# A change to a kernel

A Trainium2 kernel in Tile. Each change is traced through the code before it is run; then its result is given, and at the end why.

## The inputs

From the reference program:

~~~python
D_MODEL = 1024
BATCH = 1
SEQ = 2048
DEPTH = 1
DEC_BATCH = 8
DEC_SEQ = 4
PAST_LEN = 16384
PAGE_SIZE = 128
N_META = 16
S5_WIDTH = D_MODEL // 2
S5_GROUP = 16
S5_GROUPS = S5_WIDTH // S5_GROUP
S5_STATE = 64
GDN_HEADS = 4
GDN_DK = 128
GDN_DV = 128
GDN_KW = GDN_HEADS * GDN_DK
GDN_VW = GDN_HEADS * GDN_DV
QKV_W = 2 * GDN_KW + GDN_VW
CONV_W = 4
CHUNK = 64
D_FF = ((8 * D_MODEL + 3 * 256 - 1) // (3 * 256)) * 256
IN_W = S5_WIDTH + QKV_W + GDN_VW + 2 * GDN_HEADS + 2 * D_MODEL
EPS = 1e-6
kernel_name = "hybrid_s5_gated_deltanet_step"
F32 = jnp.float32
~~~

The reference program's inputs, by name, type and shape:

~~~text
x_prompt: float32 [1, 2048, 1024]
x_sample: float32 [8, 4, 1024]
state_s5_re: float32 [1, 8, 32, 64]
state_s5_im: float32 [1, 8, 32, 64]
state_gdn: float32 [1, 8, 4, 128, 128]
state_conv: float32 [1, 8, 3, 1536]
meta_tokens: float32 [16, 1024]
norm_mix_pre: float32 [1, 1024]
norm_mix_post: float32 [1, 1024]
norm_ffn_pre: float32 [1, 1024]
norm_ffn_post: float32 [1, 1024]
w_in: float32 [1, 1024, 4616]
s5_A_re: float32 [1, 32, 64]
s5_A_im: float32 [1, 32, 64]
s5_B_re: float32 [1, 32, 64, 16]
s5_B_im: float32 [1, 32, 64, 16]
s5_C_re: float32 [1, 32, 16, 64]
s5_C_im: float32 [1, 32, 16, 64]
s5_log_dt: float32 [1, 32]
s5_D: float32 [1, 512]
w_s5_glu_a: float32 [1, 512, 1024]
w_s5_glu_b: float32 [1, 512, 1024]
gdn_conv_w: float32 [1, 4, 1536]
gdn_A_log: float32 [1, 4]
gdn_dt_bias: float32 [1, 4]
gdn_norm: float32 [1, 128]
w_gdn_out: float32 [1, 512, 1024]
w_out: float32 [1, 1024, 1024]
w_ffn_gate: float32 [1, 1024, 2816]
w_ffn_up: float32 [1, 1024, 2816]
w_ffn_down: float32 [1, 2816, 1024]
~~~

## The kernel

This version passes the check below. Parts that the changes do not touch are left out, as marked.

~~~python
import math
from contextlib import ExitStack
import concourse.bass as bass
import concourse.tile as tile
from concourse import mybir
F32 = mybir.dt.float32
F32R = mybir.dt.float32r
I32 = mybir.dt.int32
BF16 = mybir.dt.bfloat16
AF = mybir.ActivationFunctionType
OP = mybir.AluOpType
PSUM = bass.MemoryType.PSUM
P = 128
D = 1024
NM = 16
SEQ = 2048
NB = 4
BLK = SEQ // NB
NSQ = 8
TS = 4
SMP = NSQ * TS
H = 4
FF = 2816
IN_W = 4616
EPS = 1e-6
C_U, C_Q, C_K, C_V, C_Z, C_AB, C_G = 0, 512, 1024, 1536, 2048, 2560, 2568
NL = (NM + SEQ) // 8
UW = NL + 16
YW = NL + 8
SPC = 64
QW = SPC + SEQ
XW = SEQ + SMP
MAGIC = 12582912.0
# ... lines 34 to 36 left out
PW = 560
CW = 592
def ap_of(t, off, dims):
    return bass.AP(tensor=t.tensor, offset=t.offset + off, ap=[list(d) for d in dims])
class Trunk:
    def __init__(self, ctx, tc, io, upto=99):
        self.ctx, self.tc, self.nc, self.io = ctx, tc, tc.nc, io
        self.upto = upto
    def scratch(self, name, shape):
        if name in self.io:
            return self.io[name]
        t = self.tc.dram_tile(list(shape), F32, name=name)
        return t if isinstance(t, bass.AP) else t[tuple(slice(None) for _ in shape)]
    def pool(self, name, bufs, stack=None, **kw):
        return (stack or self.ctx).enter_context(self.tc.tile_pool(name=name, bufs=bufs, **kw))
    def c2(self, name):
        return self.cv.tile([P, CW], F32, tag="c2", bufs=self.nc2, name=name)
    def g2(self, name):
        return self.gd.tile([P, H, P], F32, tag="g2", bufs=8, name=name)
    def rsqrt(self, out, x, mul, add, tag):
        nc, v = self.nc, self.nc.vector
        shp = list(x.shape)
        xx = self.small.tile(shp, F32, tag=f"rsx{tag}", name="rsx")
        t = self.small.tile(shp, F32, tag=f"rst{tag}", name="rst")
        ii = self.small.tile(shp, I32, tag=f"rsi{tag}", name="rsi")
        y = self.small.tile(shp, F32, tag=f"rsy{tag}", name="rsy")
        v.tensor_scalar(xx, x, mul, add, op0=OP.mult, op1=OP.add)
# ... lines 64 to 70 left out
    def exp(self, out, x, tag):
        v = self.nc.vector
        shp = list(x.shape)
        n = self.small.tile(shp, F32, tag=f"exn{tag}", name="exn")
        r = self.small.tile(shp, F32, tag=f"exr{tag}", name="exr")
        e = self.small.tile(shp, I32, tag=f"exe{tag}", name="exe")
        v.tensor_scalar(r, x, -87.0, 88.0, op0=OP.max, op1=OP.min)
        v.tensor_scalar(n, r, LOG2E, MAGIC, op0=OP.mult, op1=OP.add)
# ... lines 79 to 87 left out
    def wload(self, parts, eng=0):
        nc = self.nc
        raw = self.wp.tile([P, 1024], F32, tag="wr", bufs=self.wraw, name="wr")
        hi = self.wp.tile([P, 1024], F32R, tag="wh", bufs=self.wbufs, name="wh")
        lo = self.wp.tile([P, 1024], F32R, tag="wl", bufs=self.wbufs, name="wl")
        n = 0
        for src, c0, c1, a in parts:
# ... lines 95 to 97 left out
            nc.sync.dma_start(dst, src)
            n = max(n, c1)
        nc.scalar.activation(hi[:, :n], raw[:, :n], AF.Copy)
        c = n * 11 // 32
        nc.gpsimd.tensor_sub(lo[:, :c], raw[:, :c], hi[:, :c].bitcast(F32))
        nc.vector.tensor_sub(lo[:, c:n], raw[:, c:n], hi[:, c:n].bitcast(F32))
        return hi, lo
    def wcols(self, w, c0, m, k=D):
        n = w.shape[1]
        kt = k // P
        return ap_of(w, c0, [[n, P], [P * n, kt], [1, m]])
    def mm3(self, ps, wh, wl, xh, xl, first, last):
        t = self.nc.tensor
        t.matmul(ps, wh, xh, start=first, stop=False)
        t.matmul(ps, wh, xl, start=False, stop=False)
        t.matmul(ps, wl, xh, start=False, stop=last)
    def constants(self):
        nc = self.nc
        c = self.const = self.pool("const", 1)
        self.small = self.pool("small", 2)
        self.g_mix = c.tile([P, 8], F32, name="g_mix")
        nc.sync.dma_start(self.g_mix, ap_of(self.io["norm_mix_pre"], 0, [[1, P], [P, 8]]))
        jp = c.tile([P, P], I32, name="jp")
        nc.gpsimd.iota(jp, pattern=[[1, P]], base=0, channel_multiplier=-1)
        self.ident = c.tile([P, P], F32, name="ident")
        nc.vector.tensor_scalar(self.ident, jp, 0.0, None, op0=OP.is_equal)
        self.triu = c.tile([P, P], F32, name="triu")
        nc.vector.tensor_scalar(self.triu, jp, 0.0, None, op0=OP.is_ge)
        self.mlo = c.tile([P, P], F32, name="mlo")
        nc.vector.tensor_scalar(self.mlo, jp, 0.0, None, op0=OP.is_lt)
        self.perm = c.tile([P, P], F32, name="perm")
        perm = self.small.tile([P, P], F32, tag="permn", bufs=1, name="permn")
        nc.vector.tensor_scalar(self.perm, jp, 64.0, None, op0=OP.is_equal)
        nc.vector.tensor_scalar(perm, jp, -64.0, None, op0=OP.is_equal)
        nc.vector.tensor_sub(self.perm, self.perm, perm)
        self.ones = c.tile([P, P], F32, name="ones")
        nc.vector.memset(self.ones, 1.0)
    def gains(self):
        nc, c = self.nc, self.const
        def col(name, n):
            t = c.tile([P, n], F32, name="c_" + name)
            a = self.io[name]
            nc.sync.dma_start(t, ap_of(a, 0, [[1, P], [P, n]]))
            return t
        self.g_ffn = col("norm_ffn_pre", 8)
        self.g_gdn = col("gdn_norm", 1)
        self.cw = c.tile([P, 4, 12], F32, name="cw")
        nc.sync.dma_start(self.cw, ap_of(self.io["gdn_conv_w"], 0, [[1, P], [1536, 4], [P, 12]]))
        self.alog = c.tile([P, H], F32, name="alog")
        nc.sync.dma_start(self.alog, ap_of(self.io["gdn_A_log"], 0, [[0, P], [1, H]]))
        self.dtb = c.tile([P, H], F32, name="dtb")
        nc.sync.dma_start(self.dtb, ap_of(self.io["gdn_dt_bias"], 0, [[0, P], [1, H]]))
        self.nea = c.tile([P, H], F32, name="nea")
        self.exp(self.nea, self.alog, "h")
        nc.vector.tensor_scalar(self.nea, self.nea, -1.0, None, op0=OP.mult)
    def load_tokens(self, b, meta):
        nc, io = self.nc, self.io
        xp, xs, mt = io["x_prompt"], io["x_sample"], io["meta_tokens"]
        for i in range(5 if b == 0 else 4):
            t = self.tm.tile([P, D], F32, tag="tm", name="xt")
# ... lines 158 to 172 left out
    def rstd_of(self, tiles, tag):
        nc = self.nc
        n = len(tiles)
        ss = self.small.tile([P, 5], F32, tag="ss" + tag, name="ss")
        rs = self.small.tile([P, 5], F32, tag="rs" + tag, name="rs")
        if any(r < P for _, r, _ in tiles):
            nc.vector.memset(ss, 1.0)
        for i, (t, r, _) in enumerate(tiles):
            j = self.c2("sq").bitcast(BF16)[:, :D]
            nc.scalar.activation(j[:r], t[:r], AF.Square, accum_out=ss[:r, i:i + 1])
        self.rsqrt(rs[:, :n], ss[:, :n], 1.0 / D, EPS, "5")
        return rs
    def to_features(self, tiles, gain, hi, lo, inplace):
# ... lines 186 to 188 left out
        for i, (t, r, c) in enumerate(tiles):
            y = t if inplace else self.tm.tile([P, D], F32, tag="tm", name="xn")
# ... lines 191 to 194 left out
        for k0 in range(0, 8, 2):
            ps = self.pt.tile([P, 2, 256], F32, tag="pt", name="pst")
# ... lines 197 to 206 left out
    def pairs(self, it):
        out = []
        for t in it:
            out.append(t)
            if len(out) == 2 or t[2] + t[1] >= BLK + SMP or (t[1] < P):
                yield out
                out = []
        if out:
            yield out
    def proj(self, ps, wh, wl, xh, xl, m, c0, c1, kts=8, koff=0, first=True, last=True):
        for i in range(kts):
            k = i
            a, b = wh[:, koff + i * m:koff + (i + 1) * m], wl[:, koff + i * m:koff + (i + 1) * m]
            self.mm3(ps, a, b, xh[k // 2][:, k % 2, c0:c1], xl[k // 2][:, k % 2, c0:c1],
                     first and i == 0, last and i == kts - 1)
    def p1_setup(self):
        nc, io = self.nc, self.io
        z = self.const.tile([P, 64], F32, name="zero")
        nc.vector.memset(z, 0.0)
        self.zero = z
        for m in range(4):
            for s, c in ((4, NL), (0, NL + 8)):
                nc.sync.dma_start(self.u_d[P * m:P * m + P, s:s + 4, c:c + 8],
                                  z[:, 0:32].rearrange("p (s n) -> p s n", s=4))
        for m in range(12):
            nc.sync.dma_start(ap_of(self.qkv_d, m * P * QW + NM, [[QW, P], [1, 16]]), z[:, 0:16])
        sts = []
        for i in range(2):
            st = self.tm.tile([P, D], F32, tag="tm", name="stc")[:24, :768]
            nc.sync.dma_start(st, io["state_conv"].rearrange("o b j w -> (o b j) w")[:, 768 * i:768 * i + 768])
            sts.append(st)
        self.stT = self.p1c.tile([P, 12, NSQ, 3], F32, name="stT")
        for m in range(12):
            ps = self.pt.tile([P, BLK], F32, tag="pt", name="pst")
            nc.tensor.transpose(ps[:, 0:24], sts[m // 6][:, m % 6 * P:(m % 6 + 1) * P], self.ident[:24, :24])
            nc.scalar.activation(self.stT[:, m].rearrange("p b j -> p (b j)"), ps[:, 0:24], AF.Copy)
        self.carry = [self.p1c.tile([P, 12, 3], F32, name=f"carry{i}") for i in range(2)]
        nc.vector.memset(self.carry[0], 0.0)
        self.cvo = self.p1c.tile([P, 12, 9, 3], F32, name="cvo")
    def colgroups(self, width):
        return [(0, width // 2), (width // 2, width)] if width > BLK else [(0, width)]
    def p1_u(self, b, m, xh, xl, w):
# ... lines 249 to 251 left out
        nn = 66 if b == 0 else 64
        ut = self.c2("ut").rearrange("p (s n) -> p s n", s=8)
        for c0, c1 in self.colgroups(width):
            ps = self.pm.tile([P, BLK], F32, tag="pm", name="psu")[:, :c1 - c0]
# ... lines 256 to 267 left out
    def p1_qkv(self, b, m, xh, xl, w_):
        nc = self.nc
        width = PW if b == 0 else BLK
        np_ = NM + BLK if b == 0 else BLK
        raw = self.c2("raw")
        nc.vector.tensor_copy(raw[:, 0:3], self.carry[b % 2][:, m])
        rs = None
        if b == 0:
            rs = self.small.tile([P, NSQ, 7], F32, tag="raws", bufs=2, name="raws")
            nc.vector.tensor_copy(rs[:, :, 0:3], self.stT[:, m])
        for c0, c1 in self.colgroups(width):
            ps = self.pm.tile([P, BLK], F32, tag="pm", name="psq")[:, :c1 - c0]
            self.proj(ps, *w_, xh, xl, P, c0, c1)
            e = min(c1, np_)
            nc.scalar.activation(raw[:, 3 + c0:3 + e], ps[:, :e - c0], AF.Copy)
            if e < c1:
                nc.scalar.activation(rs[:, :, 3:7], ps[:, e - c0:].rearrange("p (b t) -> p b t", t=4), AF.Copy)
        if b < NB - 1:
            nc.vector.tensor_copy(self.carry[(b + 1) % 2][:, m], raw[:, np_:np_ + 3])
        else:
            nc.vector.tensor_copy(self.cvo[:, m, 0], raw[:, np_:np_ + 3])
        y = self.c2("cy")
        t = self.c2("ct")
        w = [self.cw[:, j, m:m + 1] for j in range(4)]
        yp = y[:, :np_]
        nc.vector.tensor_scalar(yp, raw[:, 0:np_], w[0], None, op0=OP.mult)
        for j in range(1, 4):
            nc.vector.scalar_tensor_tensor(yp, raw[:, j:j + np_], w[j], yp, op0=OP.mult, op1=OP.add)
        tot = np_
        if b == 0:
            nc.vector.tensor_copy(self.cvo[:, m, 1:9], rs[:, :, 4:7])
            tot = np_ + SMP
            ys = y[:, np_:tot].rearrange("p (b t) -> p b t", t=4)
            nc.vector.tensor_scalar(ys, rs[:, :, 0:4], w[0], None, op0=OP.mult)
            for j in range(1, 4):
                nc.vector.scalar_tensor_tensor(ys, rs[:, :, j:j + 4], w[j], ys, op0=OP.mult, op1=OP.add)
        nc.scalar.activation(t[:, :tot], y[:, :tot], AF.Tanh, scale=0.5)
        nc.vector.scalar_tensor_tensor(y[:, :tot], t[:, :tot], 1.0, y[:, :tot], op0=OP.add, op1=OP.mult)
        r0 = m * P * QW
        if b == 0:
            nc.sync.dma_start(ap_of(self.qkv_d, r0, [[QW, P], [1, NM]]), y[:, 0:NM])
            nc.sync.dma_start(ap_of(self.qkv_d, r0 + 32, [[QW, P], [1, SMP]]), y[:, np_:tot])
            nc.sync.dma_start(ap_of(self.qkv_d, r0 + SPC, [[QW, P], [1, BLK]]), y[:, NM:np_])
        else:
            nc.sync.dma_start(ap_of(self.qkv_d, r0 + SPC + b * BLK, [[QW, P], [1, BLK]]), y[:, :BLK])
    def gdn_setup(self):
        nc, c = self.nc, self.const
        ii = c.tile([SPC, SPC], I32, name="ii")
        ip = c.tile([SPC, 1], I32, name="ip")
        idf = c.tile([SPC, SPC], F32, name="idf")
        idp = c.tile([SPC, 1], F32, name="idp")
        nc.gpsimd.iota(ii, pattern=[[1, SPC]], base=0, channel_multiplier=0)
        nc.gpsimd.iota(ip, pattern=[[0, 1]], base=0, channel_multiplier=1)
        for t, o, by_col in ((ii, idf, True), (ip, idp, False)):
            for a, sh in ((0, 4), (32, 2)):
                sl = (slice(None), slice(a, a + 32)) if by_col else (slice(a, a + 32), slice(None))
                nc.vector.tensor_scalar(t[sl], t[sl], sh, None, op0=OP.logical_shift_right)
            nc.vector.tensor_copy(o, t)
        self.seg = c.tile([SPC, SPC], F32, name="seg")
        nc.vector.tensor_scalar(self.seg, idf, idp[:, 0:1], None, op0=OP.is_equal)
        self.triu_s = c.tile([SPC, SPC], F32, name="triu_s")
        nc.vector.tensor_mul(self.triu_s, self.seg, self.triu[:SPC, :SPC])
        self.mlo_s = c.tile([SPC, SPC], F32, name="mlo_s")
        nc.vector.tensor_mul(self.mlo_s, self.seg, self.mlo[:SPC, :SPC])
        for nm in ("gc", "beta", "egc", "ekd", "egl", "c1", "cv_", "gg"):
            setattr(self, nm, c.tile([P, 17, H], F32, name="k_" + nm))
        self.egls = c.tile([P, NSQ, H], F32, name="egls")
        raw = c.tile([P, 8, 8], F32, name="abr")
        self.abh = c.tile([P, 64], F32R, name="abh")
        self.abl = c.tile([P, 64], F32R, name="abl")
        nc.sync.dma_start(raw, self.wcols(self.w_in, C_AB, 8))
        r = raw.rearrange("p a b -> p (a b)")
        nc.scalar.activation(self.abh, r, AF.Copy)
        nc.vector.tensor_sub(self.abl, r, self.abh.bitcast(F32))
        self.U = [self.gd.tile([P, H, P], F32, name=f"U{i}") for i in range(2)]
        self.T6 = [self.gd.tile([SPC, H, SPC], F32, name=f"T6{i}") for i in range(2)]
        for u in self.U + self.T6:
            nc.gpsimd.memset(u, 0.0)
        self.S = [self.gd.tile([P, H, P], F32, name=f"S{i}") for i in range(2)]
    def chunks(self, b):
        out = [(0, SPC, 0)] if b == 0 else []
        return out + [(1 + 4 * b + i, P, SPC + BLK * b + P * i) for i in range(4)]
    def p1_ab(self, b, xh, xl):
        nc, v = self.nc, self.nc.vector
        width = PW if b == 0 else BLK
        ab = self.c2("ab")[:8, :PW]
        for c0, c1 in self.colgroups(width):
            ps = self.pm.tile([P, BLK], F32, tag="pm", name="psa")[:8, :c1 - c0]
# ... lines 356 to 360 left out
        x = self.small.tile([P, 5, 8], F32, tag="abx", bufs=2, name="abx")
        pt = self.pt.tile([P, BLK], F32, tag="pt", name="pst")
# ... lines 363 to 375 left out
        new = lambda nm: self.small.tile(sh, F32, tag="gn" + nm, bufs=1, name="gn" + nm)[:, :n]
# ... lines 377 to 394 left out
        pt = self.pt.tile([P, BLK], F32, tag="pt", name="pst")
# ... lines 396 to 401 left out
        if b == 0:
# ... lines 403 to 410 left out
            gs = self.small.tile([SPC, NSQ, H], F32, tag="gs", bufs=1, name="gs")
# ... lines 412 to 415 left out
            ge = self.small.tile([P, 32], F32, tag="ge", bufs=1, name="ge")
# ... lines 417 to 430 left out
    def decay_load(self, ci, n):
        e = self.g2("E")[:n, :, :n]
        self.nc.sync.dma_start(e, ap_of(self.gct_d, ci * H * P, [[0, n], [P, H], [1, n]]))
        return e
    def decay(self, e, ci, n, lower):
        nc = self.nc
        for h in range(H):
            nc.vector.tensor_scalar(e[:, h], e[:, h], self.gc[:n, ci, h:h + 1], 0.0,
                                    op0=OP.subtract, op1=OP.max if lower else OP.min)
        nc.scalar.activation(e, e, AF.Exp, scale=-1.0 if lower else 1.0)
    def gdn_alpha(self, b):
# ... lines 442 to 445 left out
        ssk = self.small.tile([P, 5, H], F32, tag="ssk", bufs=1, name="ssk")
        v.memset(ssk, 1.0)
        zs = []
        for i, (ci, nt, c0) in enumerate(ch):
# ... lines 450 to 454 left out
            ps = self.gp.tile([P, H, P], F32, tag="gp", name="psk")[:nt, :, :nt]
            for h in range(H):
                nc.tensor.matmul(ps[:, h], kT[:, h], kT[:, h], start=True, stop=True)
            dj = self.gd.tile([P, P], F32, tag="dj", bufs=1, name="dj")[:nt, :nt]
# ... lines 459 to 463 left out
            rk = self.small.tile([P, H], F32, tag="rk", name="rk")
            rb = self.small.tile([P, H], F32, tag="rb", name="rb")
# ... lines 466 to 475 left out
    def gdn_beta(self, chunks, v):
        nc = self.nc
        m = self.tm.tile([P, D], F32, tag="tm", name="bm").rearrange("p (a b) -> p a b", a=32)
        t = self.tm.tile([P, D], F32, tag="tm", name="bt").rearrange("p (a b) -> p a b", a=32)
        w = self.gd.tile([P, 256], F32, tag="bw", bufs=1, name="bw")
        np_ = 0
# ... lines 482 to 508 left out
    def gdn_loads(self, ci, c0):
        nc = self.nc
        n = SPC if ci == 0 else P
        T = self.gd.tile([P, H, 32], F32, tag="T32", bufs=2, name="T32")[:n]
        nc.sync.dma_start(T, ap_of(self.t_d, ci * H * 4096, [[32, n], [4096, H], [1, 32]]))
        M = None
        if ci:
            M = self.g2("M")
            nc.sync.dma_start(M, self.m_d[ci])
        e = self.decay_load(ci, n)
        x = self.gd.tile([P, 8, P], F32, tag="kq", bufs=2, name="kq")[:, :, :n]
# ... lines 520 to 523 left out
    def gdn_gamma(self, ci, T, M):
# ... lines 525 to 527 left out
        U = self.U[ci % 2]
        V = self.gd.tile([P, H, 32], F32, tag="U32", bufs=1, name="U32")[:n]
# ... lines 530 to 534 left out
        px = self.gp.tile([P, H, P], F32, tag="gp", name="px")
        X = self.gd.tile([P, H, 32], F32, tag="X", bufs=1, name="X")
# ... lines 537 to 541 left out
        po = self.gp.tile([P, H, P], F32, tag="gp", name="po")
# ... lines 543 to 552 left out
        px = self.gp.tile([P, H, P], F32, tag="gp", name="px")
        X2 = self.gd.tile([SPC, H, SPC], F32, tag="X2", bufs=1, name="X2")
# ... lines 555 to 557 left out
        po = self.gp.tile([P, H, P], F32, tag="gp", name="po")
# ... lines 559 to 562 left out
    def bc(self, coef, ci, n):
        return coef[:n, ci, :, None].to_broadcast([n, H, P])
    def gdn_prep(self, ci, T, M, e, x, xv):
# ... lines 566 to 568 left out
        U = self.gdn_gamma(ci, T, M)
        msk = (self.triu_s if ci == 0 else self.triu)[:, None, :].to_broadcast([n, H, n])
        nc.gpsimd.tensor_tensor(e, e, msk, op=OP.mult)
        kp = self.gp.tile([P, H, P], F32, tag="gp", name="kp")[:n]
# ... lines 573 to 576 left out
        vp = self.gp.tile([P, H, P], F32, tag="gp", name="vp")[:n]
# ... lines 578 to 581 left out
        pq = self.gp.tile([P, H, P], F32, tag="gp", name="pq")[:n, :, :n]
# ... lines 583 to 588 left out
    def q_norm(self, sq, n):
        nc = self.nc
        pn = self.gp.tile([P, H, P], F32, tag="gp", name="pn")[:n, 0, 0:H]
        for h in range(H):
            nc.tensor.matmul(pn[:, h:h + 1], sq[:, h], self.ones[:, 0:1], start=True, stop=True)
        qn = self.small.tile([P, H], F32, tag="qn", bufs=2, name="qn")[:n]
        nc.vector.tensor_copy(qn, pn)
        return qn
    def o_out(self, o, sq, n, lo, hi, col):
        nc, v = self.nc, self.nc.vector
        ss = self.small.tile([P, H], F32, tag="oss", name="oss")
        rs = self.small.tile([P, H], F32, tag="ors", name="ors")
        k2 = self.small.tile([P, H], F32, tag="ok2", name="ok2")
        j = self.gd.tile([P, P], F32, tag="oj", bufs=1, name="oj")
        r = slice(lo, hi)
        qn = self.q_norm(sq, n)
        for h in range(H):
            nc.scalar.activation(j[r], o[r, h], AF.Square, accum_out=ss[r, h:h + 1])
        v.tensor_scalar(k2[r], qn[r], EPS * P, 4 * EPS * EPS * P, op0=OP.mult, op1=OP.add)
        v.scalar_tensor_tensor(ss[r], ss[r], 1.0 / P, k2[r], op0=OP.mult, op1=OP.add)
        self.rsqrt(rs[r], ss[r], 1.0, 0.0, "o")
        v.tensor_tensor(o[r], o[r], rs[r, :, None].to_broadcast([hi - lo, H, P]), op=OP.mult)
        pT = self.gp.tile([P, H, P], F32, tag="gp", name="pT")
        w = hi - lo
        for h in range(H):
            nc.tensor.transpose(pT[:, h, :w], o[r, h], self.ident[r, r])
        oT = self.g2("oT")
        nc.scalar.activation(oT[:, :, :w], pT[:, :, :w], AF.Copy)
        nc.sync.dma_start(ap_of(self.on_d, col, [[SEQ + SMP, P], [P * (SEQ + SMP), H], [1, w]]), oT[:, :, :w])
    def gdn_chunk(self, ci, c0):
# ... lines 619 to 624 left out
        pk = self.gp.tile([P, H, P], F32, tag="gp", name="pk")
# ... lines 626 to 630 left out
        pv = self.gp.tile([P, H, P], F32, tag="gp", name="pv")
# ... lines 632 to 635 left out
        pS = self.gp.tile([P, H, P], F32, tag="gp", name="pS")
# ... lines 637 to 641 left out
        pq = self.gp.tile([P, H, P], F32, tag="gp", name="pqs")
        for h in range(H):
            nc.tensor.matmul(pq[:, h], x[:, h], S[:, h], start=True, stop=True)
        v.tensor_tensor(o, pq, self.bc(self.egc, ci, P), op=OP.mult)
        po = self.gp.tile([P, H, P], F32, tag="gp", name="pqv")
# ... lines 647 to 653 left out
    def gdn_special(self):
# ... lines 655 to 659 left out
        R = slice(32, SPC)
        pk = self.gp.tile([P, H, P], F32, tag="gp", name="pks")
        def load_S(h):
            s8 = self.tm.tile([P, D], F32, tag="tm", name="Ss").rearrange("p (b d) -> p b d", b=NSQ)
            nc.sync.dma_start(s8, io["state_gdn"].rearrange("o b h k v -> (o h) k b v")[h])
            return s8
# ... lines 666 to 673 left out
        ks = self.gd.tile([P, H, 2, 32], F32, tag="X2", bufs=1, name="ks")
# ... lines 675 to 677 left out
        pt = self.gp.tile([P, H, P], F32, tag="gp", name="pkt")
        po = self.gp.tile([P, H, P], F32, tag="gp", name="pqt")
# ... lines 680 to 688 left out
        pv = self.gp.tile([P, H, P], F32, tag="gp", name="pv")[:SPC]
# ... lines 690 to 693 left out
        pS = self.gp.tile([P, H, P], F32, tag="gp", name="pS")
# ... lines 695 to 697 left out
        po = self.gp.tile([P, H, P], F32, tag="gp", name="pqv")
# ... lines 699 to 701 left out
        for h in range(H):
            vm = self.tm.tile([P, D], F32, tag="tm", name="vm").rearrange("p (q d) -> p q d", q=NSQ)
# ... lines 704 to 706 left out
            for q0 in (0, 4):
                pS = self.gp.tile([P, H, P], F32, tag="gp", name="pSs")
# ... lines 709 to 717 left out
    def s5_setup(self):
        nc, v, gp, io = self.nc, self.nc.vector, self.nc.gpsimd, self.io
        c = self.const
        G = 32
        tmp = self.c2("s5a")
        sm = lambda i: tmp[:, 32 * i:32 * i + 32]
        lam = self.c2("lam")[:32, :256]
        for i, nm in enumerate(("s5_A_re", "s5_A_im")):
            for k in range(2):
                nc.sync.dma_start(lam[:, P * i + 64 * k:P * i + 64 * k + 64], io[nm].rearrange("o g p -> (o g) p"))
        lr, li, dt, th, ld, mg, ar, ai, nr, t1, t2, t3 = [sm(i) for i in range(12)]
        for i, d in enumerate((lr, li)):
            ps = self.pt.tile([P, BLK], F32, tag="pt", name="pst")
            nc.tensor.transpose(ps[:, 0:32], lam[:, P * i:P * i + P], self.ident[:32, :32])
            v.tensor_copy(d, ps[:, 0:32])
        nc.sync.dma_start(ld, ap_of(io["s5_log_dt"], 0, [[0, P], [1, G]]))
# ... lines 734 to 737 left out
        self.rr = c.tile([P, G], F32, name="rr")
# ... lines 739 to 741 left out
        TWO_PI = 2.0 * math.pi
# ... lines 743 to 747 left out
        self.hpi = c.tile([P, 1], F32, name="hpi")
# ... lines 749 to 755 left out
        f2, f2h, f2l = t3[:, 0:16], nr[:, 0:16], nr[:, 16:32]
        v.tensor_copy(f2[lo], f[lo, 0:G:2])
        v.tensor_copy(f2[hi], f[hi, 1:G:2])
        fr_ = self.small.tile([P, 16], F32R, tag="s5fr", bufs=1, name="s5fr")
        v.tensor_copy(fr_, f2)
        v.tensor_copy(f2h, fr_.bitcast(F32))
        v.tensor_sub(f2l, f2, f2h)
        nnt = self.c2("s5n")
        nn = nnt[:, :NL]
        ni = nnt.bitcast(I32)[:, NL:2 * NL]
        gp.iota(ni, pattern=[[1, NL]], base=0, channel_multiplier=0)
        v.tensor_copy(nn, ni)
        yield
        for q0 in range(0, G // 2, 3):
            sets = []
            for q in range(q0, min(q0 + 3, G // 2)):
                cs = self.c2("rcs")[:, :2 * NL].rearrange("p (k n) -> p k n", k=2)
                b, a = cs[:, 0], cs[:, 1]
                v.tensor_scalar(a, nn, f2h[:, q:q + 1], None, op0=OP.mult)
                v.tensor_scalar(b, a, MAGIC, -MAGIC, op0=OP.add, op1=OP.add)
                gp.tensor_sub(a, a, b)
                v.scalar_tensor_tensor(a, nn, f2l[:, q:q + 1], a, op0=OP.mult, op1=OP.add)
                v.tensor_scalar(b, a, MAGIC, -MAGIC, op0=OP.add, op1=OP.add)
                gp.tensor_sub(a, a, b)
                v.scalar_tensor_tensor(b, a, -1.0, a, op0=OP.mult, op1=OP.max)
                sets.append((q, cs))
                yield
            if q0 == 0:
                nc.scalar.activation(ai, th, AF.Sin)
                nc.scalar.activation(ar, t1, AF.Sin, scale=-1.0, bias=self.hpi[:, 0:1])
            for q, cs in sets:
                nc.scalar.activation(cs[:, 1], cs[:, 1], AF.Sin, scale=TWO_PI)
                nc.scalar.activation(cs[:, 0], cs[:, 0], AF.Sin, scale=-TWO_PI, bias=self.hpi[:, 0:1])
            for q, cs in sets:
                nc.sync.dma_start(self.cs_d[2 * q:2 * q + 2].rearrange("g p k n -> (g p) k n"), cs)
            yield
        v.tensor_mul(ar, ar, mg)
        v.tensor_mul(ai, ai, mg)
        pv = lambda t, i: t[:, 288 * i:288 * i + 288].rearrange("p (t g) -> p t g", t=9)
        pwt, rwt = self.c2("s5p"), self.c2("s5r")
        PR, PI, R1, R2 = pv(pwt, 0), pv(pwt, 1), pv(rwt, 0), pv(rwt, 1)
# ... lines 797 to 809 left out
        self.a4r = c.tile([P, G], F32, name="a4r")
        self.a4i = c.tile([P, G], F32, name="a4i")
# ... lines 812 to 834 left out
        for hf in range(2):
# ... lines 836 to 853 left out
            BS = g16(bt, 1)
# ... lines 855 to 857 left out
            CR, CI = g16(cc, 0), g16(cc, 1)
            for nm, dst in (("s5_C_re", CR), ("s5_C_im", CI)):
# ... lines 860 to 862 left out
                ps = self.pt.tile([P, BLK], F32, tag="pt", name="pst")
# ... lines 864 to 867 left out
            for g0 in range(h0, h0 + 16, 4):
# ... lines 869 to 885 left out
                V = f4(self.c2("V"), 9)
                outer(V, (CR, CI), (R1, R2), "-", 0, 9)
                nc.sync.dma_start(self.wv_d[gs, :, 2].rearrange("g p (t c) -> p g t c", c=16), V[:, :, 1:9])
                ps = self.pt.tile([P, BLK], F32, tag="pt", name="pst")
# ... lines 890 to 892 left out
                K = self.tm.tile([P, D], F32, tag="tm", name="s5k")[:16].rearrange("p (g k) -> p g k", g=4)
                gp.memset(K[:, :, 0:P], 0.0)
                nc.scalar.activation(K[:, :, P:256], ps[:16].rearrange("p (g k) -> p g k", g=4), AF.Copy)
                dg = self.small.tile([16, 64], F32, tag="s5dg", bufs=1, name="dg").rearrange("p (g k) -> p g k", g=4)
# ... lines 897 to 907 left out
                W = f4(self.c2("W"), 8)
                outer(W, (BR, BI), (W1, W2), "+", 0, 8)
                ps = self.pt.tile([P, BLK], F32, tag="pt", name="pst")
                for i in range(4):
                    nc.tensor.transpose(ps[:, P * i:P * i + P], W[:, i].rearrange("p t c -> p (t c)"), self.ident)
                Wo = self.tm.tile([P, D], F32, tag="tm", name="s5w").rearrange("p (g k m) -> p g k m", g=4, k=2)
# ... lines 914 to 919 left out
    def s5_states(self):
        nc, io = self.nc, self.io
        t = self.p1c.tile([P, 864], F32, name="s5h")
# ... lines 923 to 927 left out
        for i in range(2):
# ... lines 929 to 931 left out
            ps = self.pt.tile([P, BLK], F32, tag="pt", name="pst")
# ... lines 933 to 935 left out
    def s5_load(self, g):
        nc = self.nc
        U = self.c2("U")[:, :UW]
        nc.sync.dma_start(U, ap_of(self.u_d, g * 128 * UW, [[UW, 8], [8 * UW, 16], [1, UW]]))
        wv = self.g2("wv")
        nc.sync.dma_start(wv, self.wv_d[g])
        T = self.gd.tile([P, P], F32, tag="T", bufs=3, name="T")
        nc.sync.dma_start(T, self.tt_d[g])
        cs = self.c2("cs")[:, :2 * NL].rearrange("p (k n) -> p k n", k=2)
        for k in range(2):
            nc.sync.dma_start(cs[64 * k:64 * k + 64], self.cs_d[g])
        return U, wv, T, cs
    def s5_state(self, g, U, wv, T, cs):
        nc, v, gp = self.nc, self.nc.vector, self.nc.gpsimd
        pw = self.gp.tile([P, BLK], F32, tag="gp", name="pw")
        nc.tensor.matmul(pw[:, :UW], wv[:, 0], U, start=True, stop=True)
        pw2 = self.gp.tile([P, BLK], F32, tag="gp", name="pw2")
        nc.tensor.matmul(pw2[:, :NL], wv[:, 1], U[:, :NL], start=True, stop=True)
        ab = self.c2("sab")
# ... lines 955 to 968 left out
    def s5_out(self, g, U, wv, T, z):
        nc, v = self.nc, self.nc.vector
        py = self.gp.tile([P, BLK], F32, tag="gp", name="py")[:, :YW]
# ... lines 972 to 981 left out
        v.scalar_tensor_tensor(y, q, 1.0, py, op0=OP.add, op1=OP.mult)
        nc.sync.dma_start(ap_of(self.y_d, g * 128 * YW, [[YW, 8], [8 * YW, 16], [1, YW]]), y)
    def s5_finish(self):
        nc, v, io = self.nc, self.nc.vector, self.io
        ps = self.pt.tile([P, BLK], F32, tag="pt", name="pst")
        nc.tensor.matmul(ps[:, 0:32], self.perm, self.glast, start=True, stop=True)
        hf = self.small.tile([P, 2, 32], F32, tag="s5hf", bufs=1, name="hf")
# ... lines 989 to 991 left out
        ps = self.pt.tile([P, BLK], F32, tag="pt", name="pst")
# ... lines 993 to 1002 left out
        ps = self.pt.tile([P, BLK], F32, tag="pt", name="pst")
# ... lines 1004 to 1012 left out
    def p1_gate(self, b, m, xh, xl, w):
# ... lines 1014 to 1017 left out
        for c0, c1 in self.colgroups(width):
            ps = self.pm.tile([P, BLK], F32, tag="pm", name="psg")[:, :c1 - c0]
# ... lines 1020 to 1029 left out
    def load_cols(self, dst, src, row, b):
        nc = self.nc
        nc.sync.dma_start(dst[:, 0:BLK], ap_of(src, row * XW + b * BLK, [[XW, P], [1, BLK]]))
        if b == 0:
            nc.sync.dma_start(dst[:, BLK:BLK + SMP], ap_of(src, row * XW + SEQ, [[XW, P], [1, SMP]]))
    def split(self, x, hi, lo, scale):
        self.nc.scalar.activation(hi, x, AF.Copy, scale=scale)
        self.nc.vector.scalar_tensor_tensor(lo, x, scale, hi.bitcast(F32), op0=OP.mult, op1=OP.subtract)
    def pages(self, n):
        new = lambda nm: [self.pg.tile([P, 2, PW], F32R, tag="pg", name=nm) for _ in range(n)]
        return new("pgh"), new("pgl")
    def rows_out(self, hs, ls, acc, tiles, wu, first):
        nc = self.nc
        for (a, r, c0) in acc:
            for half in range(2):
                cs = slice(BLK * half, BLK * half + BLK)
                ps = self.pm.tile([P, BLK], F32, tag="pm", name="psr")[:r]
# ... lines 1047 to 1056 left out
    def p2_prep(self, b):
        nc, v = self.nc, self.nc.vector
        width = BLK + SMP if b == 0 else BLK
        oh, ol = self.pages(2)
        for h in range(H):
            o, z = self.c2("on"), self.c2("zz")
            self.load_cols(o, self.on_d, h * P, b)
            self.load_cols(z, self.zg_d, h * P, b)
            v.scalar_tensor_tensor(o[:, :width], o[:, :width], self.g_gdn[:, 0:1], z[:, :width],
                                   op0=OP.mult, op1=OP.mult)
            self.split(o[:, :width], oh[h // 2][:, h % 2, :width], ol[h // 2][:, h % 2, :width], 0.5)
        sh, sl = self.pages(2)
        for m in range(4):
            y = self.c2("ys")
            n0 = 2 + 64 * b
            rows = self.y_d[P * m:P * m + P]
            nc.sync.dma_start(y[:, 0:BLK].rearrange("p (j n) -> p j n", j=8), rows[:, :, n0:n0 + 64])
            if b == 0:
                nc.sync.dma_start(y[:, BLK:BLK + SMP].rearrange("p (j n) -> p j n", j=4), rows[:, 0:4, NL:YW])
            for c0, c1, j in ((0, BLK, 8), (BLK, BLK + SMP, 4)):
                if c0 >= width:
                    continue
                vw = lambda t: t.rearrange("p (n j) -> p n j", j=j)
                self.split(y[:, c0:c1].rearrange("p (j n) -> p n j", j=j),
                           vw(sh[m // 2][:, m % 2, c0:c1]), vw(sl[m // 2][:, m % 2, c0:c1]), 0.5)
        return oh, ol, sh, sl
    def p2_mix(self, b, prep, tail, nxt):
# ... lines 1084 to 1087 left out
        acc = [(self.tm.tile([P, D], F32, tag="tm", name="acc"), P, P * i) for i in range(4)]
        if b == 0:
            acc.append((self.tm.tile([P, D], F32, tag="tm", name="acc"), SMP, BLK))
        for part in range(4):
# ... lines 1092 to 1094 left out
            mh = self.pg.tile([P, 2, PW], F32R, tag="pg", name="mh")
            ml = self.pg.tile([P, 2, PW], F32R, tag="pg", name="ml")
            for q in range(2):
# ... lines 1098 to 1101 left out
                for c0, c1 in cgs:
                    w = c1 - c0
                    cl = slice(c0, c1)
                    def prod(wt, xh, xl, nm):
                        ps = self.pm.tile([P, BLK], F32, tag="pm", name=nm)[:, :w]
                        for k in range(4):
                            ks = slice(256 * k + P * q, 256 * k + P * q + P)
                            self.mm3(ps, wt[0][:, ks], wt[1][:, ks], xh[k // 2][:, k % 2, cl],
                                     xl[k // 2][:, k % 2, cl], k == 0, k == 3)
                        return ps
# ... lines 1112 to 1127 left out
    def p2_tail(self, b, acc, fh, fl):
        nc, v, io = self.nc, self.nc.vector, self.io
        for grp in self.pairs(acc):
            rs = self.rstd_of(grp, "m")
            for i, (a, r, c) in enumerate(grp):
                x = self.tm.tile([P, D], F32, tag="tm", name="xr")
# ... lines 1134 to 1140 left out
    def row(self, b, c):
        return BLK * b + c if c < BLK else SEQ
    def p2_ffn(self, fs, tail, nxt):
        nc, v, io = self.nc, self.nc.vector, self.io
        prep = None
        accs = [[(self.tm.tile([P, D], F32, tag="tm", name="facc"), r, c) for r, c in tl] for _, _, _, tl in fs]
        for part in range(FF // 256):
            hs = [(self.pg.tile([P, 2, PW], F32R, tag="pg", name="hdh"),
                   self.pg.tile([P, 2, PW], F32R, tag="pg", name="hdl")) for _ in fs]
            for q in range(2):
# ... lines 1151 to 1153 left out
                for (b, fh, fl, _), (hh, hl) in zip(fs, hs):
                    for c0, c1 in self.colgroups(BLK + SMP if b == 0 else BLK):
                        w = c1 - c0
                        psg = self.pm.tile([P, BLK], F32, tag="pm", name="psfg")[:, :w]
                        self.proj(psg, wg[0], wg[1], fh, fl, P, c0, c1)
                        psu = self.pm.tile([P, BLK], F32, tag="pm", name="psfu")[:, :w]
# ... lines 1160 to 1172 left out
    def p2_end(self, bs, accs):
        nc, v, io = self.nc, self.nc.vector, self.io
        for b, acc in zip(bs, accs):
            for grp in self.pairs(acc):
                rs = self.rstd_of(grp, "f")
                for i, (a, r, c) in enumerate(grp):
                    x = self.tm.tile([P, D], F32, tag="tm", name="x2")
# ... lines 1180 to 1188 left out
    def conv_out(self):
        nc, io = self.nc, self.io
        for i in range(2):
            co = self.tm.tile([P, D], F32, tag="tm", name="co")[:27, :768]
            for m0 in range(6 * i, 6 * i + 6, 3):
                ps = self.pt.tile([P, BLK], F32, tag="pt", name="pst")
                for m in range(m0, m0 + 3):
                    nc.tensor.transpose(ps[:27, (m - m0) * P:(m - m0 + 1) * P],
                                        self.cvo[:, m].rearrange("p a b -> p (a b)"), self.ident)
                nc.scalar.activation(co[:, (m0 - 6 * i) * P:(m0 - 6 * i + 3) * P], ps[:27, :384], AF.Copy)
            cs = slice(768 * i, 768 * i + 768)
            nc.sync.dma_start(io["p_conv"].rearrange("o b j w -> (o b j) w")[:, cs], co[0:3])
            nc.sync.dma_start(io["s_conv"].rearrange("o b j w -> (o b j) w")[:, cs], co[3:27])
    def run(self):
        nc, io = self.nc, self.io
        flat = lambda n: io[n].rearrange("o k n -> (o k) n")
        self.w_in, self.w_ga, self.w_gb = flat("w_in"), flat("w_s5_glu_a"), flat("w_s5_glu_b")
        self.w_go, self.w_o = flat("w_gdn_out"), flat("w_out")
        self.w_fg, self.w_fu, self.w_fd = flat("w_ffn_gate"), flat("w_ffn_up"), flat("w_ffn_down")
        G = 32
        for nm, shape in (("m_d", (17, P, H, P)), ("t_d", (17, H, 4, 32, 32)), ("on_d", (512, XW)),
                          ("zg_d", (20 * P, XW)), ("tt_d", (G, P, P)), ("wv_d", (G, P, 4, P)),
                          ("cs_d", (G, 64, 2, NL)), ("y_d", (G * 16, 8, YW)), ("x2_d", (XW, D)),
                          ("u_d", (G * 16, 8, UW)), ("qkv_d", (1536, QW)), ("gct_d", (17, H, P))):
            setattr(self, nm, self.scratch(nm, shape))
        self.pt = self.pool("pt", 1, space=PSUM)
        self.constants()
        with ExitStack() as ph:
            self.nc2, self.wbufs, self.wraw = 11, 2, 2
            self.wp = self.pool("wp", 1, ph)
            self.gd = self.pool("gd", 1, ph)
            self.p1c = self.pool("p1c", 1, ph)
            self.pga = self.pool("pga", 8, ph)
            self.pgb = self.pool("pgb", 8, ph)
            self.tm = self.pool("tm", 4, ph)
            self.cv = self.pool("cv", 2, ph)
            self.pm = self.pool("pm", 4, ph, space=PSUM)
            self.gp = self.pool("gp", 3, ph, space=PSUM)
            self.qa, self.qb = [], [self.s5_setup()]
            for p in range(2):
                self.p1(p)
            self.drain(self.qb)
            self.drain(self.qa)
        with ExitStack() as ph:
            self.nc2, self.wbufs, self.wraw = 7, 3, 2
            kw = dict(reuse_waits="tile")
            self.wp = self.pool("wp2", 1, ph, **kw)
            rows = self.pool("rows", 1, ph, **kw)
            self.tm = self.pool("tm2", 10, ph, **kw)
            self.cv = self.pool("cv2", 2, ph, **kw)
            self.pg = self.pool("pg", 20, ph, **kw)
            self.pm = self.pool("pm2", 7, ph, space=PSUM, **kw)
            self.r_post, self.r_fpost = [self.row_gain(rows, n) for n in ("norm_mix_post", "norm_ffn_post")]
            prep, tail = self.p2_prep(0), []
            for p in range(2):
                fs = []
                for b in (2 * p, 2 * p + 1):
                    acc, prep = self.p2_mix(b, prep, tail, b + 1 if b % 2 == 0 else None)
                    self.drain(tail)
                    fh, fl = self.pages(4)
                    fs.append((b, fh, fl, [(r, c) for _, r, c in acc]))
                    tail.append(self.p2_tail(b, acc, fh, fl))
                prep, end = self.p2_ffn(fs, tail, 2 if p == 0 else None)
                tail.append(end)
            self.drain(tail)
    def row_gain(self, pool, name):
        t = pool.tile([P, D], F32, name="r_" + name)
        self.nc.sync.dma_start(t, ap_of(self.io[name], 0, [[0, P], [1, D]]))
        return t
    def step(self, q, n):
        while q and n > 0:
            try:
                next(q[0])
                n -= 1
            except StopIteration:
                q.pop(0)
    def drain(self, q):
        self.step(q, 1 << 30)
    def deltas(self, b):
        for ci, nt, c0 in self.chunks(b):
            yield from (self.gdn_special() if ci == 0 else self.gdn_chunk(ci, c0))
            yield
    def alphas(self, p):
        ch = []
        for b in (2 * p, 2 * p + 1):
            yield from self.gdn_alpha(b)
            ch += self.chunks(b)
        if p == 0:
            yield from self.gdn_beta(ch[:1], self.nc.gpsimd)
        yield from self.gdn_beta([c for c in ch if c[0]], self.nc.vector)
# ... lines 1279 to 1292 left out
    def p1(self, p):
        xs = {}
        for b, pool in ((2 * p, self.pga), (2 * p + 1, self.pgb)):
            w = BLK if b % 2 else PW
            new = lambda nm: [pool.tile([P, 2, w], F32R, tag="pg", name=nm) for _ in range(4)]
            hi, lo = new("hh"), new("hl")
            for grp in self.pairs(self.load_tokens(b, True)):
                self.to_features(grp, self.g_mix, hi, lo, True)
            xs[b] = hi, lo
            if b == 0:
                self.gains()
                self.p1_setup()
                self.gdn_setup()
        u = [("u", m) for m in range(4)]
        qkv = lambda a, e: [("qkv", m) for m in range(a, e)]
        units = qkv(4, 8) + [("ab", 0)]
        gates = [("gate", m) for m in range(20)]
        units = (u if p else []) + units + qkv(0, 4) + qkv(8, 12) + gates + ([] if p else u)
        for i, (kind, m) in enumerate(units):
            if kind != "ab":
                c0 = {"u": C_U + m * P, "qkv": C_Q + m * P,
                      "gate": C_Z + m * P if m < 4 else C_G + (m - 4) * P}[kind]
                w = self.wload([(self.wcols(self.w_in, c0, P), 0, 1024, 8)])
            for b, (xh, xl) in xs.items():
                if kind == "u":
                    self.p1_u(b, m, xh, xl, w)
                elif kind == "gate":
                    self.p1_gate(b, m, xh, xl, w)
                elif kind == "ab":
                    self.p1_ab(b, xh, xl)
                else:
                    self.p1_qkv(b, m, xh, xl, w)
            if kind == "u" and m == 3 and p:
                self.drain(self.qb)
                self.qb.append(self.s5_groups())
            if kind == "qkv" and m == 3:
                self.qa.append(self.alphas(p))
            if kind == "qkv" and m == 11:
                self.qa += [self.deltas(2 * p), self.deltas(2 * p + 1)]
                if p:
                    self.conv_out()
            self.step(self.qa, 2)
            self.step(self.qb, 2)
INS = ["x_prompt", "x_sample", "state_s5_re", "state_s5_im", "state_gdn", "state_conv", "meta_tokens",
# ... lines 1337 to 1340 left out
OUTS = [("y_prompt", (1, 2048, 1024)), ("y_sample", (8, 4, 1024)),
# ... lines 1342 to 1345 left out
def trunk(tc, io, upto=99):
    with ExitStack() as ctx:
        Trunk(ctx, tc, io, upto).run()
def kernel(**inputs):
# ... lines 1350 to 1354 left out
    for name in INS:
        a = np.ascontiguousarray(inputs[name])
        arrays[name] = a
        io[name] = nc.dram_tensor(name, a.shape, mybir.dt.from_np(a.dtype), kind="ExternalInput").ap()
    for name, shape in OUTS:
        io[name] = nc.dram_tensor(name, shape, F32, kind="ExternalOutput").ap()
# ... lines 1361 to 1365 left out
~~~

## The check

Each version is built for the chip and then run in the instruction-level simulator with its race detector on. The run must end, and the outputs must be finite and agree with the reference within bounds. A version can fail by a data race, a semaphore race, a deadlock, NaN or inf, wrong values, a read of memory that it has not written, or a refusal by the build. The simulator fills memory that was never written with NaN and refuses most reads of bytes that still belong to an earlier tile. Tile gives a tile its slot at its first write; tiles of one tag take their slots in the order in which the code first writes them, while other ready work may be reordered; a deadlock over slots is found when the kernel is built. The race detector takes semaphore waits and drains, with what follows from them, as order. Queue order serves between TensorE's matmuls and transposes, except in the row-tile case below; on another engine it does not order a compute instruction's write after an earlier compute instruction's read, whatever the distance. It also counts as data races, when nothing orders them, two engines on one PSUM bank and 32-partition quadrant, reads included; two matmuls from different row tiles of one tiling mode into one bank and quadrant; and two Pool instructions in which different Q7 cores both read or both write the same 16 partitions, the cores being counted from each operand's start partition. A wait on an engine's compute instruction covers its earlier compute instructions. Most reads of SBUF or PSUM bytes last written under another tensor's name are refused, padding included.

## Change 1, to the kernel above

~~~diff
--- before.py
+++ after.py
@@ -113,13 +113,12 @@
         t.matmul(ps, wl, xh, start=False, stop=last)
     def constants(self):
         nc = self.nc
-        c = self.const = self.pool("const", 1)
-        self.small = self.pool("small", 2)
+        c = self.p1c
         self.g_mix = c.tile([P, 8], F32, name="g_mix")
         nc.sync.dma_start(self.g_mix, ap_of(self.io["norm_mix_pre"], 0, [[1, P], [P, 8]]))
         jp = c.tile([P, P], I32, name="jp")
         nc.gpsimd.iota(jp, pattern=[[1, P]], base=0, channel_multiplier=-1)
-        self.ident = c.tile([P, P], F32, name="ident")
+        self.ident = self.const.tile([P, P], F32, name="ident")
         nc.vector.tensor_scalar(self.ident, jp, 0.0, None, op0=OP.is_equal)
         self.triu = c.tile([P, P], F32, name="triu")
         nc.vector.tensor_scalar(self.triu, jp, 0.0, None, op0=OP.is_ge)
@@ -133,9 +132,9 @@
         self.ones = c.tile([P, P], F32, name="ones")
         nc.vector.memset(self.ones, 1.0)
     def gains(self):
-        nc, c = self.nc, self.const
+        nc, c = self.nc, self.p1c
         def col(name, n):
-            t = c.tile([P, n], F32, name="c_" + name)
+            t = self.const.tile([P, n], F32, name="c_" + name)
             a = self.io[name]
             nc.sync.dma_start(t, ap_of(a, 0, [[1, P], [P, n]]))
             return t
@@ -221,7 +220,7 @@
                      first and i == 0, last and i == kts - 1)
     def p1_setup(self):
         nc, io = self.nc, self.io
-        z = self.const.tile([P, 64], F32, name="zero")
+        z = self.p1c.tile([P, 64], F32, name="zero")
         nc.vector.memset(z, 0.0)
         self.zero = z
         for m in range(4):
@@ -290,7 +289,7 @@
         t = self.c2("ct")
         w = [self.cw[:, j, m:m + 1] for j in range(4)]
         yp = y[:, :np_]
-        nc.vector.tensor_scalar(yp, raw[:, 0:np_], w[0], None, op0=OP.mult)
+        nc.scalar.activation(yp, raw[:, 0:np_], AF.Copy, scale=w[0])
         for j in range(1, 4):
             nc.vector.scalar_tensor_tensor(yp, raw[:, j:j + np_], w[j], yp, op0=OP.mult, op1=OP.add)
         tot = np_
@@ -302,7 +301,7 @@
             for j in range(1, 4):
                 nc.vector.scalar_tensor_tensor(ys, rs[:, :, j:j + 4], w[j], ys, op0=OP.mult, op1=OP.add)
         nc.scalar.activation(t[:, :tot], y[:, :tot], AF.Tanh, scale=0.5)
-        nc.vector.scalar_tensor_tensor(y[:, :tot], t[:, :tot], 1.0, y[:, :tot], op0=OP.add, op1=OP.mult)
+        nc.gpsimd.scalar_tensor_tensor(y[:, :tot], t[:, :tot], 1.0, y[:, :tot], op0=OP.add, op1=OP.mult)
         r0 = m * P * QW
         if b == 0:
             nc.sync.dma_start(ap_of(self.qkv_d, r0, [[QW, P], [1, NM]]), y[:, 0:NM])
@@ -311,7 +310,7 @@
         else:
             nc.sync.dma_start(ap_of(self.qkv_d, r0 + SPC + b * BLK, [[QW, P], [1, BLK]]), y[:, :BLK])
     def gdn_setup(self):
-        nc, c = self.nc, self.const
+        nc, c = self.nc, self.p1c
         ii = c.tile([SPC, SPC], I32, name="ii")
         ip = c.tile([SPC, 1], I32, name="ip")
         idf = c.tile([SPC, SPC], F32, name="idf")
@@ -717,7 +716,7 @@
         self.o_out(o, sq, SPC, 32, SPC, SEQ)
     def s5_setup(self):
         nc, v, gp, io = self.nc, self.nc.vector, self.nc.gpsimd, self.io
-        c = self.const
+        c = self.p1c
         G = 32
         tmp = self.c2("s5a")
         sm = lambda i: tmp[:, 32 * i:32 * i + 32]
@@ -771,13 +770,13 @@
             for q in range(q0, min(q0 + 3, G // 2)):
                 cs = self.c2("rcs")[:, :2 * NL].rearrange("p (k n) -> p k n", k=2)
                 b, a = cs[:, 0], cs[:, 1]
-                v.tensor_scalar(a, nn, f2h[:, q:q + 1], None, op0=OP.mult)
-                v.tensor_scalar(b, a, MAGIC, -MAGIC, op0=OP.add, op1=OP.add)
+                gp.tensor_scalar(a, nn, f2h[:, q:q + 1], None, op0=OP.mult)
+                gp.tensor_scalar(b, a, MAGIC, -MAGIC, op0=OP.add, op1=OP.add)
                 gp.tensor_sub(a, a, b)
-                v.scalar_tensor_tensor(a, nn, f2l[:, q:q + 1], a, op0=OP.mult, op1=OP.add)
-                v.tensor_scalar(b, a, MAGIC, -MAGIC, op0=OP.add, op1=OP.add)
+                gp.scalar_tensor_tensor(a, nn, f2l[:, q:q + 1], a, op0=OP.mult, op1=OP.add)
+                gp.tensor_scalar(b, a, MAGIC, -MAGIC, op0=OP.add, op1=OP.add)
                 gp.tensor_sub(a, a, b)
-                v.scalar_tensor_tensor(b, a, -1.0, a, op0=OP.mult, op1=OP.max)
+                gp.scalar_tensor_tensor(b, a, -1.0, a, op0=OP.mult, op1=OP.max)
                 sets.append((q, cs))
                 yield
             if q0 == 0:
@@ -1211,18 +1210,20 @@
                           ("cs_d", (G, 64, 2, NL)), ("y_d", (G * 16, 8, YW)), ("x2_d", (XW, D)),
                           ("u_d", (G * 16, 8, UW)), ("qkv_d", (1536, QW)), ("gct_d", (17, H, P))):
             setattr(self, nm, self.scratch(nm, shape))
-        self.pt = self.pool("pt", 1, space=PSUM)
-        self.constants()
+        self.const = self.pool("const", 1)
         with ExitStack() as ph:
             self.nc2, self.wbufs, self.wraw = 11, 2, 2
             self.wp = self.pool("wp", 1, ph)
             self.gd = self.pool("gd", 1, ph)
             self.p1c = self.pool("p1c", 1, ph)
+            self.small = self.pool("small", 2, ph)
+            self.constants()
             self.pga = self.pool("pga", 8, ph)
             self.pgb = self.pool("pgb", 8, ph)
             self.tm = self.pool("tm", 4, ph)
             self.cv = self.pool("cv", 2, ph)
-            self.pm = self.pool("pm", 4, ph, space=PSUM)
+            self.pt = self.pool("pt", 2, ph, space=PSUM)
+            self.pm = self.pool("pm", 3, ph, space=PSUM)
             self.gp = self.pool("gp", 3, ph, space=PSUM)
             self.qa, self.qb = [], [self.s5_setup()]
             for p in range(2):
@@ -1230,14 +1231,16 @@
             self.drain(self.qb)
             self.drain(self.qa)
         with ExitStack() as ph:
-            self.nc2, self.wbufs, self.wraw = 7, 3, 2
+            self.nc2, self.wbufs, self.wraw = 7, 4, 2
             kw = dict(reuse_waits="tile")
             self.wp = self.pool("wp2", 1, ph, **kw)
             rows = self.pool("rows", 1, ph, **kw)
+            self.small = self.pool("small2", 2, ph, **kw)
             self.tm = self.pool("tm2", 10, ph, **kw)
             self.cv = self.pool("cv2", 2, ph, **kw)
             self.pg = self.pool("pg", 20, ph, **kw)
-            self.pm = self.pool("pm2", 7, ph, space=PSUM, **kw)
+            self.pt = self.pool("pt2", 3, ph, space=PSUM, **kw)
+            self.pm = self.pool("pm2", 5, ph, space=PSUM, **kw)
             self.r_post, self.r_fpost = [self.row_gain(rows, n) for n in ("norm_mix_post", "norm_ffn_post")]
             prep, tail = self.p2_prep(0), []
             for p in range(2):
@@ -1304,10 +1307,16 @@
                 self.p1_setup()
                 self.gdn_setup()
         u = [("u", m) for m in range(4)]
-        qkv = lambda a, e: [("qkv", m) for m in range(a, e)]
-        units = qkv(4, 8) + [("ab", 0)]
+        qkv = [("qkv", m) for m in (4, 5, 6, 7, 0, 1, 2, 3, 8, 9, 10, 11)]
         gates = [("gate", m) for m in range(20)]
-        units = (u if p else []) + units + qkv(0, 4) + qkv(8, 12) + gates + ([] if p else u)
+        units = u if p else []
+        for i, x in enumerate(qkv):
+            units.append(x)
+            if i % 2 or not p:
+                units.append(gates.pop(0))
+            if i == 3:
+                units.append(("ab", 0))
+        units += gates + ([] if p else u)
         for i, (kind, m) in enumerate(units):
             if kind != "ab":
                 c0 = {"u": C_U + m * P, "qkv": C_Q + m * P,
~~~

### Trace

1. The hunks in order.
 - `constants`: stops opening `const` and `small`. g_mix, jp, triu, mlo, perm and ones move to `p1c`; ident stays in `const`.
 - `gains`: cw, alog, dtb and nea go to `p1c`; the `col` tiles stay in `const`.
 - `p1_setup`: zero goes to `p1c`.
 - `p1_qkv`: the first tap moves from VectorE to ScalarE, `AF.Copy, scale=w[0]`. The final `(t+1)*y` moves to GpSimd.
 - `gdn_setup` and `s5_setup`: constants go to `p1c`; five ops of the angle reduction move to GpSimd.
 - `run`: `const` is opened outside, `small` once per phase. PSUM pools become pt 2, pm 3, gp 3 in phase 1 and pt2 3, pm2 5 in phase 2. wbufs becomes 4 in phase 2.
 - `p1`: the gates are interleaved with the qkv units.

2. Are the pools open before use? `self.const` opens before the `with`. Inside it, `self.p1c`, then `self.small`, then `self.constants()`. `constants` allocates from `c`, `self.const` and `self.small` (permn) only, and uses neither pt nor tm. `self.s5_setup()` is a generator, because it contains `yield`, so its body first runs in `self.step(self.qb, 2)`, when cv, pt and tm exist. `gains` runs in p1 with small open. In phase 2 `self.small` and `self.pt` are rebound before `row_gain` and `p2_prep`.

3. Is any tile moved to p1c read in phase 2, after p1c is closed? Printed phase 2 reads: `self.g_gdn[:, 0:1]` in `p2_prep`, made by `col`, which still uses `self.const`; g_ffn is the same; `self.ident` is in const. ones is read in `q_norm`, perm in `s5_finish`, triu and mlo in the gdn code, cw in `p1_qkv`, hpi in `s5_setup`: all phase 1, since `self.drain(self.qb)` and `self.drain(self.qa)` both precede the end of the first `with`. Lines of `p2_mix`, `p2_tail`, `p2_ffn`, `rows_out` and `rsqrt` are partly left out; no printed line of phase 2 names a moved tile.

4. PSUM banks: pt `[P, 2, 256]` or `[P, BLK]` F32 is 2048 bytes, one bank. gp `[P, H, P]` is also one bank. Phase 1: 2+3+3 = 8. Phase 2: 3+5 = 8. Both equal the eight banks per partition that the Trainium skill's PSUM page gives. The old pt stayed open through both phases (1+4+3, 1+7); the new one closes with phase 1, so the sums are complete.

5. Can fewer pm slots deadlock? In `p1_qkv` one psq is taken per column group, read by the activation and free. For b=0, `colgroups(560)` gives (0,280),(280,560), sequential. p1_ab's psa and the others likewise take one per trip. In phase 2 `p2_ffn` shows psg and psu together, two. `p2_mix` makes its tiles through `prod`; its calls are left out. `rows_out` takes one per half. The printed live count is two of five.

6. Phase 2 SBUF. wp2: wr 2×4096 + wh 4×4096 + wl 4×4096 = 40960. rows: 8192. tm2: 40960. cv2: 7×2368 = 16576. pg: 20×4480 = 89600. const is about 576 bytes after padding. small2 now holds only phase 2's tags: ss and rs for "m", "f" and the "n" of `to_features`, and the four rsqrt "5" tiles, about 640 bytes. Total near 197500 against about 208 KiB, with about 15 KiB free. Phase 1 keeps the same tiles under other pool names, so its sum does not grow.

7. Name collisions in p1c, a pool with one buffer: existing printed names are stT, carry0, carry1, cvo, s5h. Moved names are g_mix, jp, triu, mlo, perm, ones, cw, alog, dtb, nea, zero, ii, ip, idf, idp, seg, triu_s, mlo_s, k_gc and its kin, egls, abr, abh, abl, rr, hpi, a4r, a4i. None coincides.

8. `nc.scalar.activation(yp, raw[:, 0:np_], AF.Copy, scale=w[0])`: w[0] is `self.cw[:, 0, m:m+1]`, a [P,1] SBUF operand. The Trainium skill's ScalarE page allows scale as an immediate or a per-partition pointer. The value is raw·w0, as before. raw columns 0:np_ are written: 0:3 by the carry copy, 3: onward by the psum activations (b=0: 3..283, then 283..531, as e = min(560, 528) = 528). The next reader and writer of yp is VectorE; Tile sees both tiles, so the cross-engine wait is generated.

9. `nc.gpsimd.scalar_tensor_tensor(y, t, 1.0, y, add, mult)`: c2 tiles in SBUF, no PSUM operand, so GpSimd's ban does not bite. In-place y reads and writes the same elements. All operands start at partition 0 over 128 partitions, so core k keeps partitions 16k to 16k+15 in each. Is this instruction allowed on GpSimd? The skill's GPSIMD page speaks of elementwise work there but does not list this form; nothing printed forbids it. This stays a residual build risk. For b=0 tot = 528+32 = 560 = PW, all written by both parts.

10. The angle reduction. gp: a = nn·f2h; b = (a+MAGIC)−MAGIC; a −= b; a = nn·f2l + a; b again; a −= b; b = max(−a, a). Same operations and operands, SBUF only; f2h and f2l columns are [P,1] from partition 0. nn is written by `v.tensor_copy(nn, ni)` before the loop. The rounding needs fp32 between op0 and op1; the skill says the ordinary GpSimd elementwise path computes in fp32. Consecutive Pool instructions share core-to-partition maps, and Tile tracks the dependency. The first trip fills q=0,1,2, the last trip (q0=15) q=15 only; the later Sin reads cs on ScalarE with a tracked wait.

11. Unit order, p=0: qkv4, gate0, qkv5, gate1, qkv6, gate2, qkv7, gate3, ab, qkv0, gate4, …, qkv3 at index 15, …, qkv11 at index 23, gate11, gates 12..19, u0..u3: 37 units, as before. p=1: u0..u3, qkv4, qkv5, gate0, qkv6, qkv7, gate1, ab, qkv0, qkv1, gate2, …, then gates 6..19. Every unit occurs once: 12 qkv, 20 gates, ab, 4 u.

12. Are producers ahead of consumers? `alphas(p)` is queued at `m == 3`, after qkv4..7, ab and qkv0..3 in both passes. `deltas` follow at `m == 11`, after 8..11, and `conv_out` there sees all twelve cvo entries. u is last in p=0, first in p=1, with `self.drain(self.qb)` after u3; s5_groups then starts. The local `qkv` is now a list and `gates.pop(0)` shortens only the list later appended. The inner `for i, x` is finished before the second `for i`.

13. Does the later start of qa risk a slot cycle? qa begins at index 15 instead of 8, so alphas meet a later part of s5_setup. Shared tags: c2 (11), tm (4), pt (now 2). `gdn_beta` holds bm and bt, two tm slots; s5_setup's printed tm tiles are s5k and s5w, each ended by its stores in its group. Together four, if all span a yield; the yields inside that part and in beta are left out. p1_qkv holds raw, cy and ct, three c2. Before the change s5_setup was stepped among qkv units too, holding s5a, s5n, up to three rcs and perhaps lam, so 6+3 = 9 of 11. At the start of p=1, qa has had 44 steps rather than 58, so deltas may still be open; the printed `o_out` uses gd and g2, not tm. No printed pair exceeds its slots.

14. Phase change: small2, pt2 and pm2 take phase 1's space. rstd_of writes ss by memset or accum_out before rsqrt reads `ss[:, :n]`, so no stale bytes are read.

15. Weighing: no printed line yields a race, a stale read or an overflow. The riskiest new access is phase 2 reading a constant whose pool closed; `t = self.const.tile([P, n], ...)` and `self.ident = self.const.tile` close it. Remaining doubts are a slot cycle from the new interleave and a refusal of GpSimd's scalar_tensor_tensor. The forecast is a pass.

Verdict before the run: it passes the check (chance of passing: 77 in 100).

### Result

The version was refused by the build.

~~~text
ValueError: I-664: Engine Pool is invalid for TensorScalarPtr instruction. Must be DVE. A scalar_tensor_tensor runs only on the Vector engine (DVE), and the compiler refuses the program. Use nc.vector.scalar_tensor_tensor
  line 1357, in trunk: Trunk(ctx, tc, io, upto).run()
  line 1230, in run: self.p1(p)
  line 1333, in p1: self.p1_qkv(b, m, xh, xl, w)
  line 304, in p1_qkv: nc.gpsimd.scalar_tensor_tensor(y[:, :tot], t[:, :tot], 1.0, y[:, :tot], op0=OP.add, op1=OP.mult)
~~~

## Trying a fix

Step 9 left this refusal open. I-664, raised at line 304 under 1333, 1230 and 1357, bars `scalar_tensor_tensor` from Pool. Change 1 moved that form in `p1_qkv` and twice in `s5_setup`, within step 10's reduction. All three need VectorE, as the message says; the `gp.tensor_scalar` calls stay.

~~~diff
--- before.py
+++ after.py
@@ -302,5 +302,5 @@
                 nc.vector.scalar_tensor_tensor(ys, rs[:, :, j:j + 4], w[j], ys, op0=OP.mult, op1=OP.add)
         nc.scalar.activation(t[:, :tot], y[:, :tot], AF.Tanh, scale=0.5)
-        nc.gpsimd.scalar_tensor_tensor(y[:, :tot], t[:, :tot], 1.0, y[:, :tot], op0=OP.add, op1=OP.mult)
+        nc.vector.scalar_tensor_tensor(y[:, :tot], t[:, :tot], 1.0, y[:, :tot], op0=OP.add, op1=OP.mult)
         r0 = m * P * QW
         if b == 0:
@@ -774,8 +774,8 @@
                 gp.tensor_scalar(b, a, MAGIC, -MAGIC, op0=OP.add, op1=OP.add)
                 gp.tensor_sub(a, a, b)
-                gp.scalar_tensor_tensor(a, nn, f2l[:, q:q + 1], a, op0=OP.mult, op1=OP.add)
+                v.scalar_tensor_tensor(a, nn, f2l[:, q:q + 1], a, op0=OP.mult, op1=OP.add)
                 gp.tensor_scalar(b, a, MAGIC, -MAGIC, op0=OP.add, op1=OP.add)
                 gp.tensor_sub(a, a, b)
-                gp.scalar_tensor_tensor(b, a, -1.0, a, op0=OP.mult, op1=OP.max)
+                v.scalar_tensor_tensor(b, a, -1.0, a, op0=OP.mult, op1=OP.max)
                 sets.append((q, cs))
                 yield
~~~

The three calls return to the engine that the message names, with the operands of the passing version, and Tile supplies the waits across engines. No tile or byte is added. The build stopped in `p1_qkv` before `s5_setup` ran, so a refusal of `gp.tensor_scalar` with the pointer scalar `f2h`, a slot cycle from the new unit order or an SBUF overflow may still be hidden. These are less likely than a pass. Chance of passing: 77 in 100.

The patched version passed the check.

The run confirms that Pool was at fault for this instruction kind, and that the remaining `gp.tensor_scalar` calls and the new unit order pass the check; it was not run on a chip. The patch cures the fault but gives up the move to Pool for three ops. No run tested the two `s5_setup` hunks alone. A Pool `tensor_scalar` on `t`, then a `tensor_tensor` into `y`, would be another way to keep that op on Pool, untried.

## Why change 1 failed

The rule comes from the build: a scalar_tensor_tensor belongs to VectorE alone, whatever its operands, schedule or size. Before the change these three lines stood on `nc.vector` and `v`, which met it. The `gp.tensor_scalar` calls passed in the patched version, so the refusal concerns this instruction kind, not Pool elementwise work in general.

On a chip. The build refuses this version, so no program exists and nothing reaches a chip.

The trace in hindsight. Step 9 went wrong. It asked whether GpSimd allows the instruction and answered "nothing printed forbids it", leaving a residual build risk: the absence of a rule was taken as leave. Step 10 was weaker still. It called the angle reduction "Same operations and operands" and checked memory, partitions and fp32, but never asked whether its two scalar_tensor_tensor lines are legal on `gp`.

The printed kernel before the change pointed the other way. Every printed scalar_tensor_tensor is on `nc.vector` or `v`, while the printed Pool compute calls are iota, memset, tensor_sub and tensor_tensor. In the s5 loop the two tensor_sub lines stood on `gp` and the two scalar_tensor_tensor lines, one directly after each of them, on `v`. The Trainium skill's VectorE page also names scalar_tensor_tensor among the instructions whose SBUF inputs the compiler back end compares.

Step 15 did name the refusal as a doubt, yet ranked it below the pass. Its other doubt, a slot cycle from the new interleave, did not come true in the patched version.

To carry over. When a change moves an elementwise op from VectorE to GpSimd, check the engine's legality per instruction kind: scalar_tensor_tensor is refused on Pool, while tensor_scalar, tensor_sub and tensor_tensor were accepted there in the patched version.
